# A change to a kernel

A Trainium2 kernel in Tile. Each change is traced through the code before it is run; then its result is given, and at the end why.

## The inputs

From the reference program:

~~~python
D_MODEL = 1024
BATCH = 1
SEQ = 512
DEPTH = 1
PLE_DIM = 256
DN_HEADS = 4
DN_HEAD_DIM = 128
DN_WIDTH = DN_HEADS * DN_HEAD_DIM
CONV_WIDTH = 4
CHUNK = 64
DA_HEADS = 4
DA_HEAD_DIM = 64
DA_V_DIM = 2 * DA_HEAD_DIM
DA_QK_WIDTH = DA_HEADS * 2 * DA_HEAD_DIM
DA_WIDTH = DA_HEADS * DA_V_DIM
Q_BLOCK = 128
N_GROUPS = 4
EXPERTS_PER_GROUP = 4
N_EXPERTS = N_GROUPS * EXPERTS_PER_GROUP
TOP_K_IN_GROUP = 2
EXPERT_FF = 256
IN_SIZES = (3 * DN_WIDTH, DN_WIDTH, DN_HEADS, DN_HEADS, DA_QK_WIDTH, DA_QK_WIDTH, DA_WIDTH, 2 * D_MODEL)
IN_DIM = sum(IN_SIZES)
LN_EPS = 1e-5
RMS_EPS = 1e-6
kernel_name = 'hybrid_deltanet_diffattn_hmoe_deepnorm'
_first_inputs = setup_inputs
_narrow_inputs = setup_inputs
~~~

The reference program's inputs, by name, type and shape:

~~~text
x: float32 [1, 512, 1024]
p: float32 [1, 1, 512, 256]
emb_ln_g: float32 [1024]
emb_ln_b: float32 [1024]
w_in: float32 [1, 1024, 5640]
b_in: float32 [1, 5640]
conv_w: float32 [1, 4, 1536]
dn_a_log: float32 [1, 4]
dn_dt_bias: float32 [1, 4]
dn_norm_w: float32 [1, 128]
w_dn_o: float32 [1, 512, 1024]
da_lq1: float32 [1, 64]
da_lk1: float32 [1, 64]
da_lq2: float32 [1, 64]
da_lk2: float32 [1, 64]
da_subln_w: float32 [1, 128]
w_da_o: float32 [1, 512, 1024]
w_out: float32 [1, 1024, 1024]
ln1_g: float32 [1, 1024]
ln1_b: float32 [1, 1024]
w_router_group: float32 [1, 1024, 4]
b_router_group: float32 [1, 4]
w_router_expert: float32 [1, 1024, 16]
b_router_expert: float32 [1, 16]
w_exp_gate: float32 [1, 16, 1024, 256]
w_exp_up: float32 [1, 16, 1024, 256]
w_exp_down: float32 [1, 16, 256, 1024]
w_ple_gate: float32 [1, 1024, 1024]
b_ple_gate: float32 [1, 1024]
w_ple_proj: float32 [1, 256, 1024]
ln2_g: float32 [1, 1024]
ln2_b: float32 [1, 1024]
~~~

## The kernel

This version passes the check below. Parts that the changes do not touch are left out, as marked.

~~~python
import math
from contextlib import ExitStack, contextmanager
import concourse.bass as bass
import concourse.tile as tile
from concourse import mybir
from concourse._compat import with_exitstack
F32 = mybir.dt.float32
F32R = mybir.dt.float32r
BF16 = mybir.dt.bfloat16
I32 = mybir.dt.int32
AF = mybir.ActivationFunctionType
OP = mybir.AluOpType
AX = mybir.AxisListType
PSUM = bass.MemoryType.PSUM
DRAM = bass.MemoryType.DRAM
S = 512
D = 1024
NT = 4
NE = 16
# ... lines 20 to 25 left out
PW = 504
C_EMBG, C_EMBB, C_BIN, C_CONV, C_DNW, C_SUB = 0, 8, 16, 56, 104, 105
NCOL = 106
R_ALOG, R_DT, R_LQ, R_LK = 0, 4, 8, 136
R_BB, R_BPG = 264, 784
R_EG, R_EB, R_G1, R_B1, R_G2, R_B2 = 1828, 2852, 3876, 4900, 5924, 6948
NROW = 7972
K_ID, K_U, K_ONE, K_CAP, K_M1, K_M2, K_IOTA, K_PID = 0, 128, 256, 384, 512, 576, 640, 768
K_DESC = 773
K_DIST = 780
NCST = 780 + 512
# ... lines 37 to 43 stand in the diff
DEEP, FIRST = 2, 0
LOADS, SPLITS, PGL, AHEAD, PRE, LSLOPE, LMIN = 7, 3, 8, 3, 4, 0, 3
def steps(gen):
    for _ in gen:
        pass
def weave(main, side, per):
    n = 0
    live = True
    for _ in main:
        n += 1
        if live and n % per == 0:
            live = next(side, None) is not None
    for _ in side:
        pass
@with_exitstack
def block_kernel(ctx, tc, x, pT, wA, wB, wO, wM, wPG, wPP, wE, wD, cols, rows, consts, out):
    nc = tc.nc
    PE, DVE, ACT, POOL = nc.tensor, nc.vector, nc.scalar, nc.gpsimd
    cp = ctx.enter_context(tc.tile_pool(name="cp", bufs=1))
    bp = ctx.enter_context(tc.tile_pool(name="bp", bufs=NB))
    sp = ctx.enter_context(tc.tile_pool(name="sp", bufs=3))
    mps = ExitStack()
    mp = mps.enter_context(tc.tile_pool(name="mp", bufs=NM))
    pg = ctx.enter_context(tc.tile_pool(name="pg", bufs=3, space=PSUM))
    pt = ctx.enter_context(tc.tile_pool(name="pt", bufs=5, space=PSUM))
    dp = ctx.enter_context(tc.tile_pool(name="dp", bufs=1, space=DRAM))
    n_tiles = [0]
    mids = [mp]
    def nm(base):
        n_tiles[0] += 1
        return f"{base}_{n_tiles[0]}"
    def big(shape, dt=F32, name="big"):
        return bp.tile([128] + list(shape), dt, name=nm(name), tag="B")
    def mid(shape, dt=F32, name="mid"):
        return mids[-1].tile([128] + list(shape), dt, name=nm(name), tag="M")
    def small(w, dt=F32, name="small"):
        return cp.tile([128, w], dt, name=nm(name))
    def tiny(w, name, dt=F32):
        return sp.tile([128, w], dt, name=name, tag="tiny4")
    def bank(name="ps"):
        return pt.tile([128, 512], F32, name=nm(name), tag="T")
    def gbank(name="pg"):
        return pg.tile([128, 512], F32, name=nm(name), tag="G")
    def h4(ap):
        return ap.rearrange("p (h d) -> p h d", h=4)
    def bc(ap2, n):
        return ap2.rearrange("p (h o) -> p h o", o=1).to_broadcast([128, 4, n])
    def row_ap(off, n):
        return bass.AP(tensor=rows.tensor, offset=rows.offset + off, ap=[[0, 128], [1, n]])
    @contextmanager
    def strict(*engines):
# ... lines 95 to 97 left out
        for eng in engines:
            mine = [i for i in traced[n0:] if i.engine == eng.engine]
            for a_, b_ in zip(mine, mine[1:]):
                tc.add_manual_dep(b_, a_.name, mybir.DependencyInfo(mybir.DependencyClass.NoSync, mybir.DependencyReason.DATA),
# ... lines 102 to 116 left out
    warm = mid([512], BF16, name="warm")
    POOL.memset(warm, 0.0)
    wps = gbank("warmps")
    for _ in range(NWARM):
        PE.matmul(wps, warm[:, 0:128], warm, start=True, stop=True)
    cst = cp.tile([128, NKEEP], F32, name="cst")
    emb = big([2, 1024], name="emb")
    xt = [big([2, 1024], name="x") for _ in range(2)]
# ... lines 125 to 129 left out
    er, sel = mid([512], name="er")[:4], mid([512], name="sel")[:4]
    eh, el_, sr = (mid([512], F32R, name="es")[:4] for _ in range(3))
# ... lines 132 to 135 left out
        DVE.tensor_tensor(el_, er, eh.bitcast(F32), op=OP.subtract)
    def spread_emb(i):
        ps = bank("pse")
        sl = slice((i % 2) * 512, (i % 2 + 1) * 512)
        for j, part in enumerate((eh, el_)):
            PE.matmul(ps, sr[:, i * 128:(i + 1) * 128], part, start=j == 0, stop=j == 1)
        if EC[i] == "A":
            ACT.activation(emb[:, i // 2, sl], ps, AF.Copy)
        else:
            DVE.tensor_copy(emb[:, i // 2, sl], ps)
    col = cp.tile([128, NCOL], F32, name="col")
# ... lines 147 to 150 left out
    iota = cst[:, K_IOTA:K_IOTA + 128]
    pid = cst[:, K_PID:K_PID + 4]
    dummy = cst[:, K_PID + 4:K_PID + 5]
    desc = cst[:, K_DESC:K_DESC + 4]
    half = cp.tile([128, 32], F32, name="half")
    POOL.memset(half[:, :16], -0.5)
    POOL.memset(half[:, 16:], 0.5)
    junk = cp.tile([128, 128], F32, name="junk")
    def pool_pow(out_ap, in_ap, n, neg=True):
        e = half[:, 0:n] if neg else half[:, 16:16 + n]
        POOL.tensor_tensor(out_ap, in_ap, e, op=OP.pow)
    stream = [("PP", 0, wPP, [2, 1024])]
    for c in range(2):
        stream.append(("B", c, wB[c], [8, 260]))
    for c in range(12):
        stream.append(("A", c, wA[c], [8, 256]))
    for a in range(2):
        for j in range(2):
            stream.append(("A", 12 + 4 * a + 2 * j, wA[12 + 4 * a + 2 * j], [8, 256]))
            stream.append(("A", 13 + 4 * a + 2 * j, wA[13 + 4 * a + 2 * j], [8, 256]))
            stream.append(("O", (a, j), wO[a, j], [4, 512]))
    for c in range(4):
# ... lines 173 to 186 stand in the diff
    loads = []
    def flat(ap, nd):
        return ap if nd == 2 else ap.rearrange("p a b -> p (a b)")
    def load_to(n):
        while nload[0] < min(n, len(stream)):
            i = nload[0]
            k, _, src, shp = stream[i]
            raw[i] = big(shp, name="w" + k)
            if i:
                nc.sync.dma_start(flat(raw[i], 3), flat(src, 3))
            else:
# ... lines 198 to 204 stand in the diff
    def split_to(n, lo_eng=DVE):
        while nsplit[0] < min(n, 2 * len(stream)):
            i, j = divmod(nsplit[0], 2)
            k, _, _, shp = stream[i]
            load_to(i + 1)
            n2, w = shp[0] // 2, shp[1]
            r = raw[i][:, j * n2:(j + 1) * n2, :]
# ... lines 212 to 215 left out
            if j:
                raw.pop(i)
            nsplit[0] += 1
    def weights(kind, idx, loads=3, splits=2):
        n = where[kind, idx]
        n2 = stream[n][3][0] // 2
        load_to(n + 1 + loads)
        def get(k, sl=slice(None)):
            j, kk = divmod(k, n2)
            split_to(2 * n + j + 1 + splits)
            hl = parts[n, j]
            return hl[:, 0, kk, sl], hl[:, 1, kk, sl]
        return get
    def mm3(ps, n, term):
        for i in range(n):
            (lh, ll), (rh, rl) = term(i)
            PE.matmul(ps, lh, rh, start=i == 0, stop=False)
            PE.matmul(ps, lh, rl, start=False, stop=False)
            PE.matmul(ps, ll, rh, start=False, stop=i == n - 1)
            yield 1
    for ch in "prw01c32":
# ... lines 237 to 239 left out
        elif ch == "c":
            load_c0()
        elif ch == "p":
            nc.sync.dma_start(ptile, pT)
        elif ch == "w":
# ... lines 245 to 252 left out
    bb = [mid([260], name="bb") for _ in range(2)]
    for i in range(2):
        nc.sync.dma_start(bb[i], row_ap(R_BB + 260 * i, 260))
    ppd = dp.tile([S, D], F32, name="ppd")
# ... lines 257 to 261 left out
    def ple_proj():
        w = weights("PP", 0, loads=2, splits=0)
        po = [big([2, 1024], name="PPo") for _ in range(2)]
        for t in range(NT):
            tq = slice(t * 128, (t + 1) * 128)
            for nh in range(2):
                ps = gbank()
                sl = slice(nh * 512, (nh + 1) * 512)
                yield from mm3(ps, 2, lambda k: ((pth[:, k, tq], ptl[:, k, tq]), w(k, sl)))
                ACT.activation(po[t // 2][:, t % 2, sl], ps, AF.Copy, scale=0.5 / ALPHA)
            nc.sync.dma_start(ppd[tq, :], po[t // 2][:, t % 2, :])
    hTh = [big([4, 512], F32R, name="hTh") for _ in range(2)]
    hTl = [big([4, 512], F32R, name="hTl") for _ in range(2)]
    h0d = dp.tile([S, D], F32, name="h0d")
# ... lines 276 to 286 left out
    def affine(ht, mu, r, gb):
        DVE.scalar_tensor_tensor(ht, ht, mu, gb[:, 0, :], op0=OP.subtract, op1=OP.mult)
        DVE.scalar_tensor_tensor(ht, ht, r, gb[:, 1, :], op0=OP.mult, op1=OP.add)
    def norm_rows(ht, r, gb, eps=LN_EPS):
        affine(ht, row_stats(ht, r, eps), r, gb)
    def turn_rows(ht, hh, hl, tq):
        for kk in range(2):
            ps = bank("psh")
            for k in range(4):
                PE.transpose(ps[:, k * 128:(k + 1) * 128], ht[:, (kk * 4 + k) * 128:(kk * 4 + k + 1) * 128], ident)
            ACT.activation(hh[kk][:, :, tq], h4(ps), AF.Copy)
            DVE.tensor_tensor(hl[kk][:, :, tq], h4(ps), hh[kk][:, :, tq].bitcast(F32), op=OP.subtract)
# ... lines 299 to 304 left out
    def turn0(t):
        turn_rows(x_rows(t), hTh, hTl, slice(t * 128, (t + 1) * 128))
# ... lines 307 to 309 left out
    def cut0(t):
        return tuple(v[:, t:t + 1] for v in (nmu0, ss0, rstd0))
    def sums0(t):
        nmu, ss, rs = cut0(t)
        z = mus[t] = big([1024], name="z0")
        ACT.activation(z, x_rows(t), AF.Copy, accum_out=nmu)
        DVE.tensor_scalar(nmu, nmu, -1.0 / D, None, op0=OP.mult)
    def squares0(t):
        nmu, ss, rs = cut0(t)
        ACT.activation(mus[t], x_rows(t), AF.Square, bias=nmu, accum_out=ss)
        DVE.tensor_scalar(ss, ss, 1.0 / D, LN_EPS, op0=OP.mult, op1=OP.add)
        pool_pow(rs, ss, 1)
        DVE.tensor_tensor(nmu, nmu, rs, op=OP.mult)
    def bias0(t):
        nmu, _, rs = cut0(t)
        DVE.scalar_tensor_tensor(nmu, mus[t], -1.0, rs, op0=OP.mult, op1=OP.mult)
    def white0(t):
        nmu, _, rs = cut0(t)
        ACT.activation(x_rows(t), x_rows(t), AF.Identity, bias=nmu, scale=rs)
    def hk(k):
        return hTh[k // 4][:, k % 4, :], hTl[k // 4][:, k % 4, :]
    def cut(pair, tq):
        return pair[0][:, tq], pair[1][:, tq]
    ple = ple_proj()
    def ple_steps(n):
        for _ in range(n):
            next(ple, None)
    VB = big([4, 520], name="VB")
    def vda(c, t):
        w = weights("B", c)
        ps = gbank()
        tq = slice(t * 128, (t + 1) * 128)
        steps(mm3(ps[:, :260], 8, lambda k: (cut(hk(k), tq), w(k))))
        DVE.tensor_tensor(VB[:, t, c * 260:(c + 1) * 260], ps[:, :260], bb[c], op=OP.add)
    def token(k):
        eng = POOL if k[-1] == "P" else DVE
        c, n = k[0], int(k.rstrip("P")[1:] or 0)
        if c == "E":
            split_emb()
        elif c == "e":
            spread_emb(n)
        elif c == "m":
            mus[n] = stats0(n)
        elif c == "p":
            split_p(eng)
        elif c == "s":
            split_to(n, eng)
        elif c == "a":
            affine(x_rows(n), mus[n], rstd0[:, n:n + 1], emb)
        elif c == "l":
            ple_steps(n)
        elif c == "u":
            sums0(n)
        elif c == "q":
            squares0(n)
        elif c == "k":
            bias0(n)
        elif c == "w":
            white0(n)
        elif c in "gb":
            eng.tensor_tensor(x_rows(n), x_rows(n), emb[:, c == "b", :], op=OP.mult if c == "g" else OP.add)
        elif c == "t":
            turn0(n)
        elif c == "v":
            vda(n // 10, n % 10)
    HEAD = "E0 pP s2 e1 m0 e3 e2 e0 l1 l1 u1 l1 l1 l1 a0 l1 q1 l1 m3 l1 t0 w1 l1 l1 a3 l1 g1P s3 b1P s4 l99 t3 v00 t1 m2 v13 v11 a2 v01 l1 v03 t2 v10 v02 v12"
    with strict(PE, DVE, ACT, POOL):
        for k in HEAD.split():
            token(k)
    for t in range(NT):
        keep0(t)
    bw3, dnw, nbq, hb, ndum = (small(n, name="k") for n in (12, 2, 4, 16, 1))
    eal = small(4, name="eal")
    with behind(DVE):
# ... lines 384 to 388 left out
        DVE.tensor_scalar(ndum, dummy, -1.0, None, op0=OP.mult)
    with behind(ACT):
        ACT.activation(eal, rw[:, R_ALOG:R_ALOG + 4], AF.Exp)
    def proj(c, use):
        w = weights("A", c)
        for i in range(2):
            ps = gbank()
            yield from mm3(ps, 8, lambda k: (w(k, slice(i * 128, (i + 1) * 128)), hk(k)))
# ... lines 397 to 399 left out
    def conv_to(dst, b0):
        def use(b, ps):
            pad = mid([515], name="pad")
            POOL.memset(pad[:, 0:3], 0.0)
            w = [col[:, C_CONV + 4 * b + j:C_CONV + 4 * b + j + 1] for j in range(4)]
            ACT.activation(pad[:, 3:515], ps, AF.Identity, bias=bcol(b))
            acc = mid([512], name="acc")
            ACT.activation(acc, ps, AF.Identity, bias=bw3[:, b:b + 1], scale=w[3])
            for j in range(3):
                DVE.scalar_tensor_tensor(acc, pad[:, j:j + 512], w[j], acc, op0=OP.mult, op1=OP.add)
            th = mid([512], name="th")
            ACT.activation(th, acc, AF.Tanh, scale=0.5)
            DVE.scalar_tensor_tensor(dst[:, b - b0, :], th, 1.0, acc, op0=OP.add, op1=OP.mult)
# ... lines 413 to 419 left out
    b2 = cp.tile([128, 4, 4], F32, name="b2")
    ACT.activation(b2, VB[:, :, 256:260], AF.Tanh, scale=0.5)
    DVE.tensor_scalar(b2, b2, 1.0, 0.5, op0=OP.add, op1=OP.mult)
    ax = cp.tile([128, 4, 4], F32, name="ax")
    DVE.tensor_tensor(ax, VB[:, :, 516:520],
                      rw[:, R_DT:R_DT + 4].rearrange("p (o h) -> p o h", o=1).to_broadcast([128, 4, 4]), op=OP.add)
    aa = cp.tile([128, 4, 4], F32, name="aa")
    DVE.scalar_tensor_tensor(aa, ax, -1.0, ax, op0=OP.mult, op1=OP.max)
    ACT.activation(aa, aa, AF.Exp, scale=-1.0)
    DVE.tensor_scalar(aa, aa, 1.0, None, op0=OP.add)
    ACT.activation(aa, aa, AF.Ln)
    gg = cp.tile([128, 4, 4], F32, name="gg")
    DVE.scalar_tensor_tensor(gg, ax, 0.0, aa, op0=OP.max, op1=OP.add)
    DVE.scalar_tensor_tensor(gg, gg, -1.0, eal.rearrange("p (o h) -> p o h", o=1).to_broadcast([128, 4, 4]),
# ... lines 434 to 436 left out
    oeps, ww, nw, sv = (small(16, name="s") for _ in range(4))
    b2f = b2.rearrange("p a b -> p (a b)")
    PT = big([4, 4, 128], name="PT")
    AT = big([4, 4, 128], name="AT")
    X = big([4, 4, 128], name="X")
# ... lines 442 to 445 left out
    PBd = dp.tile([4, 4, 4, 32, 32], F32, name="PBd")
    XBd = dp.tile([4, 4, 4, 32, 32], F32, name="XBd")
    def hcol(a, c, h):
        return a[:, c * 4 + h:c * 4 + h + 1]
    def prep_k():
# ... lines 451 to 472 left out
        DVE.tensor_tensor(ww, rc, b2f, op=OP.mult)
        DVE.tensor_scalar(nw, ww, -1.0, None, op0=OP.mult)
        DVE.tensor_scalar(se, se, 0.25, None, op0=OP.mult)
        pool_pow(sv, se, 16, neg=False)
        yield 1
        for c in range(4):
            tk = slice(c * 128, (c + 1) * 128)
            psr = bank("psr")
            for h in range(4):
                PE.matmul(psr[:, h * 128:(h + 1) * 128], g2[:, c * 4 + h:c * 4 + h + 1].to_broadcast([128, 128]), upper,
                          start=True, stop=True)
            E = AT[:, c]
# ... lines 485 to 526 left out
    def zgate(b, ps):
        zb = mid([512], name="zb")
        ACT.activation(zb, ps, AF.Identity, bias=bcol(b))
        th = mid([512], name="zth")
        ACT.activation(th, zb, AF.Tanh, scale=0.5)
# ... lines 532 to 542 left out
    def inverse():
# ... lines 544 to 552 left out
        for c in range(4):
            tk = slice(c * 128, (c + 1) * 128)
# ... lines 555 to 558 left out
            DVE.transpose(T[:, c].rearrange("p a b -> p (a b)"), X[:, c].rearrange("p a b -> p (a b)"))
# ... lines 560 to 566 left out
        mk = cst[:, K_M1:K_M1 + 64].rearrange("p (o n s) -> p o n s", o=1, n=2).to_broadcast([128, 4, 2, 32])
        Zs = []
        for c in range(4):
# ... lines 570 to 572 left out
            Z = mid([4, 128], name="Z")
            POOL.memset(Z, 0.0)
            DVE.tensor_tensor(ev(Z), q4(pz[:, 0:256]), mk, op=OP.mult)
            Zs.append(Z)
            yield 1
        for c in range(4):
            Z, Xc, Tc = Zs[c], X[:, c], T[:, c]
# ... lines 580 to 587 left out
        for c in range(4):
# ... lines 589 to 591 left out
            Z = mid([4, 64], name="Z2")
            ACT.activation(Z[64:128].rearrange("p h s -> p (h s)"), pz[64:128, 0:256], AF.Copy)
            Zs.append(Z)
            yield 1
        for c in range(4):
            px = bank("px")
            for h in range(4):
                PE.matmul(px[0:64, h * 64:(h + 1) * 64], Zs[c][64:128, h, :], X[64:128, c, h, 64:128], start=True, stop=True)
            ACT.activation(X[0:64, c, :, 64:128], px[0:64, 0:256].rearrange("p (h s) -> p h s", h=4), AF.Copy)
            yield 1
    def scan():
        ST = None
        for c in range(4):
            tk = slice(c * 128, (c + 1) * 128)
            c4 = slice(c * 4, c * 4 + 4)
# ... lines 607 to 609 left out
            vs = mid([4, 128], name="vs")
# ... lines 611 to 622 left out
            for h in range(4):
                PE.matmul(py[:, h * 128:(h + 1) * 128], X[:, c, h, :], vs[:, h, :], start=True, stop=True)
            vt = mid([4, 128], name="vt")
            DVE.tensor_tensor(vt, h4(py), bc(ww[:, c4], 128), op=OP.mult)
            yield 1
            if c < 3:
# ... lines 629 to 631 left out
                SN = mid([4, 128], name="ST")
# ... lines 633 to 638 left out
            if c:
# ... lines 640 to 642 left out
                os_ = mid([4, 128], name="os")
# ... lines 644 to 663 left out
    def split_o(c, po):
        tk = slice(c * 128, (c + 1) * 128)
        oh, ol = OHL[0]
        f = mid([4, 128], name="of")
# ... lines 668 to 684 left out
    ltm = mid([2, 64], name="ltm")
    lqk = mid([256], name="lqk")
# ... lines 687 to 689 left out
    DVE.tensor_reduce(lsum[:, 0:2], ltm, axis=AX.X, op=OP.add)
# ... lines 691 to 698 left out
    LO, HI = slice(0, 64), slice(64, 128)
    def attention():
        OHL[1] = (big([4, 512], F32R, name="AH"), big([4, 512], F32R, name="AL"))
        st = {}
        def prep(h):
            q, k = QA[:, h, :], KA[:, h, :]
            kl = mid([512], F32R, name="kl")
            for m, (own, other) in enumerate(((LO, HI), (HI, LO))):
                qs, ks = mid([512], F32R, name="qs"), mid([512], F32R, name="ks")
# ... lines 708 to 710 left out
                POOL.tensor_copy(ks[other], ks[own])
# ... lines 712 to 715 left out
        def score(i):
            h, qt = divmod(i, 4)
            n = (qt + 1) * 128
            tq = slice(qt * 128, (qt + 1) * 128)
# ... lines 720 to 722 left out
            for m, own in enumerate((LO, HI)):
                qs, ks = st["q", h, m], st["k", h, m]
                ps = bank("psc")
                PE.matmul(ps[:, :n], qs[:, tq], ks[:, :n], start=True, stop=False)
                PE.matmul(ps[:, :n], qs[own, tq], kl[own, :n], start=False, stop=True)
                tt = mid([512], name="tt")
# ... lines 729 to 732 left out
                P01.append(tt)
# ... lines 734 to 737 left out
        def turn(i):
            qt = i % 4
            a = st.pop(("a", i))
# ... lines 741 to 743 left out
            aT = mid([512], name="aT")
            ACT.activation(aT[:, :(qt + 1) * 128], ps[:, :(qt + 1) * 128], AF.Copy)
            st["aT", i] = aT
        def value(i):
# ... lines 748 to 750 left out
            po, aT = st["po", h], st.pop(("aT", i))
# ... lines 752 to 755 left out
            if qt == 3:
# ... lines 757 to 764 left out
                on = mid([4, 128], name="on")
                DVE.tensor_tensor(on, h4(po), bc(r4, 128), op=OP.mult)
                st["on", h] = on
        def finish(h):
            on = st.pop(("on", h))
            ps = bank("pot")
            for t in range(4):
                PE.transpose(ps[:, t * 128:(t + 1) * 128], on[:, t, :], ident)
            oh, ol = OHL[1][0][:, h, :], OHL[1][1][:, h, :]
            f = mid([512], name="of")
            DVE.tensor_scalar(f, ps, dnw[:, 1:2], None, op0=OP.mult)
            ACT.activation(oh, ps, AF.Copy, scale=dnw[:, 1:2])
            DVE.tensor_tensor(ol, f, oh.bitcast(F32), op=OP.subtract)
        prep(0)
        for i in range(19):
# ... lines 780 to 790 left out
            if i >= 6 and (i - 6) % 4 == 0:
                finish((i - 6) // 4)
                yield 1
    M1 = [big([4, 512], name="M1") for _ in range(2)]
    MHL = {}
    def mixing(a):
        for j in range(2):
            ths = []
            def gate(b, ps):
                th = mid([512], name="gth")
                ACT.activation(th, ps, AF.Tanh, bias=hb[:, b - 24:b - 23], scale=0.5)
                ths.append(th)
            for jj in range(2):
                yield from proj(12 + 4 * a + 2 * j + jj, gate)
            w = weights("O", (a, j))
            xh, xl = OHL[a]
            for i in range(4):
                ps = gbank()
                sl = slice(i * 128, (i + 1) * 128)
                yield from mm3(ps, 4, lambda k: (w(k, sl), (xh[:, k, :], xl[:, k, :])))
                m1 = M1[j][:, i, :]
                if a == 0:
                    DVE.scalar_tensor_tensor(m1, ths[i], 1.0, ps, op0=OP.add, op1=OP.mult)
                else:
                    DVE.scalar_tensor_tensor(ths[i], ths[i], 1.0, ps, op0=OP.add, op1=OP.mult)
                    DVE.tensor_tensor(m1, m1, ths[i], op=OP.add)
                    mh, ml = MHL[0][j][:, i, :], MHL[1][j][:, i, :]
                    ACT.activation(mh, m1, AF.Copy)
                    DVE.tensor_tensor(ml, m1, mh.bitcast(F32), op=OP.subtract)
    weave(mixing(0), attention(), 2)
# ... lines 821 to 832 stand in the diff
    h1d = dp.tile([S, D], F32, name="h1d")
    H1H = [big([4, 512], F32R, name="H1H") for _ in range(2)]
    H1L = [big([4, 512], F32R, name="H1L") for _ in range(2)]
    rstd1 = small(4, name="rstd1")
# ... lines 837 to 843 stand in the diff
        tq = slice(t * 128, (t + 1) * 128)
        ps = gbank()
        w = [weights("M", 2 * nh + i, loads=4, splits=3) for i in range(2)]
        steps(mm3(ps, 8, lambda k: (cut(two(MH, ML, k), tq), w[k // 4](k % 4))))
        s1 = h1[t // 2][:, t % 2, nh * 512:(nh + 1) * 512]
        DVE.scalar_tensor_tensor(s1, ps, 0.5 / ALPHA, s1, op0=OP.mult, op1=OP.add)
    def ln1_rows(t):
        tq = slice(t * 128, (t + 1) * 128)
# ... lines 852 to 858 stand in the diff
        n = PGW[c]
        c0 = sum(PGW[:c])
        w = weights("PG", c, loads=PGL)
        tq = slice(t * 128, (t + 1) * 128)
        ps = gbank()
        steps(mm3(ps[:, :n], 8, lambda k: (cut(two(H1H, H1L, k), tq), w(k, slice(0, n)))))
        o = 20 if c == 0 else 0
        if c == 0:
            DVE.tensor_tensor(LG[:, t, :], ps[:, :20], bpg[:, 0:20], op=OP.add)
        return ps, n, o, c0
    def gate_p_use(c, t, ps, n, o, c0):
        xb = mid([262], name="xb")
        d0 = c0 + o - 20
        e0 = d0 - PW * (c // 2)
        pp = PP[c // 2][:, t, e0:e0 + n - o]
# ... lines 874 to 883 stand in the diff
    for i, p_ in enumerate(PP):
        nc.sync.dma_start(p_, ppd[:, PW * i:PW + (D - PW) * i].rearrange("(t p) d -> p t d", p=128))
    for t in range(NT):
        wout(1, t)
        ln1_rows(t)
        if t >= 1:
            ln1_turn(t - 1)
    RT = {}
    def route():
        def t3(n, name, dt=F32):
            return cp.tile([128, 4, n], dt, name=nm(name))
        def t1(name):
            return cp.tile([128, 4], F32, name=nm(name))
        def b3(a, n):
            return a.rearrange("p (t o) -> p t o", o=1).to_broadcast([128, 4, n])
        descb = desc.rearrange("p (o e) -> p o e", o=1).to_broadcast([128, 4, 4])
        def first_max(src, name):
            m = t1(name + "m")
            DVE.tensor_reduce(m, src, axis=AX.X, op=OP.max)
            q = t3(4, name + "q")
            DVE.tensor_tensor(q, src, b3(m, 4), op=OP.is_equal)
            DVE.tensor_tensor(q, q, descb, op=OP.mult)
# ... lines 906 to 914 stand in the diff
        gs = t1("gs")
        DVE.tensor_reduce(gs, ex, axis=AX.X, op=OP.add)
        DVE.tensor_scalar(gs, gs, 2.0 * ALPHA, None, op0=OP.mult)
        gv = t1("gv")
        DVE.reciprocal(gv, gs)
        pr = cp.tile([128, 4, 4, 4], F32, name="rpr")
        l4 = t3(4, "l4")
        for t in range(4):
# ... lines 923 to 931 stand in the diff
        den = t1("den")
        DVE.tensor_scalar(den, x2, 1.0, None, op0=OP.add)
        DVE.reciprocal(den, den)
        W12 = cp.tile([128, 8], F32, name="W12")
        DVE.tensor_tensor(W12[:, 0:4], gv, den, op=OP.mult)
        DVE.tensor_tensor(W12[:, 4:8], W12[:, 0:4], x2, op=OP.mult)
        R = cp.tile([128, 8, 48], F32, name="Rr")
        mx = cp.tile([128, 4, 16], BF16, name="mx")
        for c, o_ in enumerate((o1, o2)):
            for t in range(4):
                DVE.tensor_tensor(R[:, c * 4 + t, 32:48].rearrange("p (g e) -> p g e", g=4),
                                  og[:, t, :].rearrange("p (g o) -> p g o", o=1).to_broadcast([128, 4, 4]),
                                  o_[:, t, :].rearrange("p (o e) -> p o e", o=1).to_broadcast([128, 4, 4]), op=OP.mult)
        DVE.tensor_tensor(mx, R[:, 0:4, 32:48], R[:, 4:8, 32:48], op=OP.add)
        ob = cp.tile([128, 128], BF16, name="ob")
        ub = cp.tile([128, 128], BF16, name="ub")
# ... lines 948 to 951 left out
        pp = bank("ppos")
        PE.matmul(pp[:, 0:64], ub, mx.rearrange("p a b -> p (a b)"), start=True, stop=False)
        for t in range(3):
            PE.matmul(pp[:, (t + 1) * 16:64], ob, mx[:, t:t + 1, :].to_broadcast([128, 3 - t, 16]), start=False, stop=t == 2)
        pc = bank("pcnt")
        for t in range(4):
            PE.matmul(pc[:, 0:16], ob, mx[:, t, :], start=t == 0, stop=t == 3)
        for c in range(2):
            DVE.tensor_tensor(R[:, c * 4:c * 4 + 4, 0:16], R[:, c * 4:c * 4 + 4, 32:48],
# ... lines 961 to 968 stand in the diff
        DVE.tensor_copy(cn[:, 0:16], pc[:, 0:16])
        DVE.tensor_reduce(cn[:, 16:17], cn[:, 0:16], axis=AX.X, op=OP.max)
        ci = cp.tile([128, 17], I32, name="ci")
        DVE.tensor_copy(ci, cn)
        RT["n"], RT["R"], RT["pos"] = ci, R, pos
        yield 1
        RT["g"], RT["s"], RT["w"] = slots(0)
    def slots(b):
        pos = RT["pos"]
        if b:
            pos = sp.tile([128, 8], F32, name="posb", bufs=1)
            DVE.tensor_scalar(pos, RT["pos"], -128.0 * b, None, op0=OP.add)
        pi = bank("pidx")
        for c in range(8):
# ... lines 983 to 1005 stand in the diff
        for kk in range(2):
            ps = bank("psx")
            for k in range(4):
                PE.transpose(ps[:, k * 128:(k + 1) * 128], xr[:, (kk * 4 + k) * 128:(kk * 4 + k + 1) * 128], ident)
            ks = slice(kk * 4, kk * 4 + 4)
            ACT.activation(xT[:, 0, ks, :], h4(ps), AF.Copy)
            if split:
                DVE.tensor_tensor(xT[:, 1, ks, :], h4(ps), xT[:, 0, ks, :].bitcast(F32), op=OP.subtract)
        return xT
    def up(xT, gu, mmul, th=None):
        ps = gbank("pup")
        steps(mmul(ps, 8, lambda k: ((xT[:, 0, k, :], xT[:, 1, k, :]), gu(k))))
        th = mid([512], name="eth") if th is None else th
        ACT.activation(th[:, :256], ps[:, :256], AF.Tanh, scale=0.5)
        DVE.scalar_tensor_tensor(th[:, :256], th[:, :256], 1.0, ps[:, :256], op0=OP.add, op1=OP.mult)
        DVE.tensor_tensor(th[:, 256:], th[:, :256], ps[:, 256:], op=OP.mult)
        return th
    def turn_h(th, split, hT=None):
        ps = bank("psf")
        for f in range(2):
            PE.transpose(ps[:, f * 128:(f + 1) * 128], th[:, 256 + f * 128:256 + (f + 1) * 128], ident)
        hT = mid([2, 2, 128], F32R if split else F32, name="hT") if hT is None else hT
        p3 = ps[:, :256].rearrange("p (k d) -> p k d", k=2)
        ACT.activation(hT[:, 0], p3, AF.Copy)
        if split:
            DVE.tensor_tensor(hT[:, 1], p3, hT[:, 0].bitcast(F32), op=OP.subtract)
        return hT
    def down(hT, dw, wcol, idxs, mmul, keep=None, y=None):
        y = half_slot("y") if keep is None and y is None else y
        for nh in range(2):
            ps = gbank("pdn")
            sl = slice(nh * 512, (nh + 1) * 512)
            steps(mmul(ps, 2, lambda f: ((hT[:, 0, f, :], hT[:, 1, f, :]), dw(f, sl))))
            if keep is not None:
                ACT.activation(keep[:, 0, sl], ps, AF.Copy, scale=wcol)
                DVE.scalar_tensor_tensor(keep[:, 1, sl], ps, wcol, keep[:, 0, sl].bitcast(F32), op0=OP.mult, op1=OP.subtract)
                continue
# ... lines 1043 to 1050 stand in the diff
        gate_p_use(0, t, *gate_p(0, t))
    ln1_turn(3)
    q = gate_p(1, 0)
    p3 = gate_p(0, 3)
    rt = route()
    next(rt)
    gate_p_use(1, 0, *q)
# ... lines 1058 to 1060 left out
        gate_p_use(1, t, *q[t - 1])
    units = [(1, 3)] + [(c, t) for c in (2, 3) for t in range(NT)]
    def unit():
        if units:
            c, t = units.pop(0)
            gate_p_use(c, t, *gate_p(c, t))
    unit()
# ... lines 1068 to 1095 stand in the diff
            PE.matmul(ps, l, r, start=i == 0, stop=i == n - 1)
            yield 1
    def beyond():
        top = nc.values_load(RT["n"][:1, 16:17], min_val=0, max_val=S)
        with tc.If(top > 128):
            gd = dp.tile([3, 128, 16], I32, name="ovg")
            sd = dp.tile([3, 128, 16], I32, name="ovs")
            wd = dp.tile([3, 128, 16], F32, name="ovw")
            for b in range(1, 4):
                tg, ts_, tw = slots(b)
                nc.sync.dma_start(gd[b - 1], tg)
                nc.sync.dma_start(sd[b - 1], ts_)
                nc.sync.dma_start(wd[b - 1], tw)
# ... lines 1109 to 1115 stand in the diff
                for b in range(1, 4):
                    with tc.If(cnt > 128 * b):
                        nc.sync.dma_start(ig, gd[b - 1, :, bass.ds(e, 1)])
                        nc.sync.dma_start(is_, sd[b - 1, :, bass.ds(e, 1)])
                        nc.sync.dma_start(iw, wd[b - 1, :, bass.ds(e, 1)])
# ... lines 1121 to 1162 stand in the diff
                                  stop=e == LAST[1] and i == 1)
                DVE.tensor_tensor_reduce(r[:, sl], ps, r[:, sl], scale=1.0, scalar=0.0, op0=OP.add, op1=OP.add,
                                         accum_out=rs[:, nh:nh + 1])
            nmu, ss, sd, nb = (sp.tile([128, 1], F32, name=n) for n in ("nmu", "ss", "sd", "nb"))
            DVE.tensor_scalar(nmu, rs[:, 0:1], rs[:, 1:2], -1.0 / D, op0=OP.add, op1=OP.mult)
            z = big([1024], name="z")
            ACT.activation(z, r, AF.Square, bias=nmu, accum_out=ss)
            DVE.tensor_scalar(ss, ss, 1.0 / D, LN_EPS / ALPHA ** 2, op0=OP.mult, op1=OP.add)
            pool_pow(sd, ss, 1)
            DVE.tensor_tensor(nb, nmu, sd, op=OP.mult)
            ACT.activation(z, r, AF.Identity, bias=nb, scale=sd)
            for eng, sl in ((DVE, slice(0, CUT)), (POOL, slice(CUT, D))):
                eng.tensor_tensor(z[:, sl], z[:, sl], ln2[:, 0, sl], op=OP.mult)
                eng.tensor_tensor(z[:, sl], z[:, sl], ln2[:, 1, sl], op=OP.add)
            nc.sync.dma_start(out[t * 128:(t + 1) * 128, :], z)
    finish()
    beyond()
def lay_out(i):
# ... lines 1181 to 1195 left out
    wM = np.stack([kblk(wo[kh * 512:(kh + 1) * 512, nh * 512:(nh + 1) * 512]) for nh in range(2) for kh in range(2)])
# ... lines 1197 to 1199 left out
    for j, n in enumerate(PGW):
# ... lines 1201 to 1205 left out
    wD = a["w_exp_down"][0].reshape(16, 2, 128, 1024).transpose(0, 2, 1, 3)
# ... lines 1207 to 1212 left out
    for n, s in enumerate(bstart):
        cols[:, C_BIN + n] = bi[s:s + 128]
    for n, s in enumerate(cstart):
# ... lines 1216 to 1230 left out
    cst[:, K_CAP:K_CAP + 128] = np.where(p <= j, 0.0, -BIG)
# ... lines 1232 to 1239 left out
    cst[:, K_DIST:K_DIST + 512] = np.where(dist >= 0, dist, BIG)
    arrays = {
        "x": a["x"].reshape(S, D), "pT": a["p"].reshape(S, 256).T.reshape(2, 128, S).transpose(1, 0, 2),
        "wA": wA, "wB": wB, "wO": wO, "wM": wM, "wPG": wPG, "wPP": wPP, "wE": wE, "wD": wD,
        "cols": cols, "rows": rows, "consts": cst}
    return {k: np.ascontiguousarray(v) for k, v in arrays.items()}
_ARGS = ["x", "pT", "wA", "wB", "wO", "wM", "wPG", "wPP", "wE", "wD", "cols", "rows", "consts"]
def kernel(**inputs):
# ... lines 1248 to 1253 left out
    out = nc.dram_tensor("out", (S, D), F32, kind="ExternalOutput").ap()
# ... lines 1255 to 1257 left out
    return r.results[0]["out"].reshape(1, S, D)
~~~

## The check

Each version is built for the chip and then run in the instruction-level simulator with its race detector on. The run must end, and the outputs must be finite and agree with the reference within bounds. A version can fail by a data race, a semaphore race, a deadlock, NaN or inf, wrong values, a read of memory that it has not written, or a refusal by the build. The simulator fills memory that was never written with NaN and refuses most reads of bytes that still belong to an earlier tile. Tile gives a tile its slot at its first write; tiles of one tag take their slots in the order in which the code first writes them, while other ready work may be reordered; a deadlock over slots is found when the kernel is built. The race detector takes semaphore waits and drains, with what follows from them, as order. Queue order serves between TensorE's matmuls and transposes, except in the row-tile case below; on another engine it does not order a compute instruction's write after an earlier compute instruction's read, whatever the distance. It also counts as data races, when nothing orders them, two engines on one PSUM bank and 32-partition quadrant, reads included; two matmuls from different row tiles of one tiling mode into one bank and quadrant; and two Pool instructions in which different Q7 cores both read or both write the same 16 partitions, the cores being counted from each operand's start partition. A wait on an engine's compute instruction covers its earlier compute instructions. Most reads of SBUF or PSUM bytes last written under another tensor's name are refused, padding included.

## Change 1, to the kernel above

~~~diff
--- before.py
+++ after.py
@@ -37,7 +37,9 @@
 NKEEP = 780
 NB, NM, NM2, NX, NY = 19, 16, 7, 3, 2
 UE = 4
-IFE, ALLL = 15, 0
+ORD = tuple(4 * g + i for i in range(4) for g in range(4))
+IFE, IY0 = 15, 13
+FAR = 2048.0
 KEEPR = 0
 PREPAT = 0
 POOLS = []
@@ -173,14 +175,14 @@
         stream.append(("M", c, wM[c], [4, 512]))
     for c in range(3):
         stream.append(("PG", c, wPG[c], [8, 262]))
-    for e in range(NE):
+    for n, e in enumerate(ORD):
         stream.append(("E", (e, 0), wE[e, 0], [4, 512]))
         stream.append(("E", (e, 1), wE[e, 1], [4, 512]))
-        if 0 < e:
-            stream.append(("D", e - 1, wD[e - 1], [2, 1024]))
-        if e == UE - 1:
+        if n:
+            stream.append(("D", ORD[n - 1], wD[ORD[n - 1]], [2, 1024]))
+        if n == UE - 1:
             stream.append(("PG", 3, wPG[3], [8, 262]))
-    stream.append(("D", NE - 1, wD[NE - 1], [2, 1024]))
+    stream.append(("D", ORD[-1], wD[ORD[-1]], [2, 1024]))
     where = {(k, i): n for n, (k, i, _, _) in enumerate(stream)}
     raw, parts = {}, {}
     nload, nsplit = [0], [0]
@@ -198,7 +200,7 @@
                 for j in range(2):
                     nc.sync.dma_start(raw[i][:, j], src[:, j])
             loads.append(nc.cur_bb.bb.instructions[-1])
-            if i >= where["E", (FIRST, 0)]:
+            if i >= where["E", (ORD[0], 0)]:
                 tc.add_manual_dep(loads[i], loads[i - DEEP].name,
                                   mybir.DependencyInfo(mybir.DependencyClass.Sync, mybir.DependencyReason.DATA), reason="few loads in flight")
             nload[0] += 1
@@ -821,12 +823,23 @@
     h1 = [big([2, 1024], name="h1") for _ in range(2)]
     for t in range(NT):
         nc.sync.dma_start(h1[t // 2][:, t % 2, :], h0d[t * 128:(t + 1) * 128, :])
+    yd = dp.tile([2 * S, D], F32, name="yd")
+    zero = mid([512], name="zero")
+    POOL.memset(zero, 0.0)
+    def clear_planes(z):
+        for i in range(4):
+            nc.sync.dma_start(yd.rearrange("(p a) (b d) -> p (a b) d", p=128, b=2)[:, i * 4:(i + 1) * 4],
+                              z.rearrange("p (o d) -> p o d", o=1).to_broadcast([128, 4, 512]))
+    clear_planes(zero)
     for k in range(2):
         MHL[k] = [big([4, 512], F32R, name="MHL") for _ in range(2)]
     steps(mixing(1))
     mps.close()
     mids.append(ctx.enter_context(tc.tile_pool(name="mq", bufs=NM2)))
     hp = ctx.enter_context(tc.tile_pool(name="hp", bufs=2))
+    XR = [hp.tile([128, 1024], F32, name=f"xr{i}", tag=f"xr{i}", bufs=1) for i in range(NX)]
+    for xr in XR:
+        POOL.memset(xr, 0.0)
     MH, ML = MHL[0], MHL[1]
     ln1 = big([2, 1024], name="ln1")
     nc.sync.dma_start(ln1.rearrange("p a b -> p (a b)"), row_ap(R_G1, 2048))
@@ -837,7 +850,6 @@
     bpg = small(1044, name="bpg")
     nc.sync.dma_start(bpg, row_ap(R_BPG, 1044))
     LG = cp.tile([128, 4, 20], F32, name="LG")
-    acc = dp.tile([S + 128, D], F32, name="acc")
     def two(hi, lo, k):
         return hi[k // 4][:, k % 4, :], lo[k // 4][:, k % 4, :]
     def wout(nh, t):
@@ -852,7 +864,6 @@
         ht = h1[t // 2][:, t % 2, :]
         norm_rows(ht, rstd1[:, t:t + 1], ln1, LN_EPS / ALPHA ** 2)
         nc.sync.dma_start(h1d[tq, :], ht)
-        nc.sync.dma_start(acc[tq, PW:], ht[:, PW:])
     def ln1_turn(t):
         turn_rows(h1[t // 2][:, t % 2, :], H1H, H1L, slice(t * 128, (t + 1) * 128))
     def gate_p(c, t):
@@ -874,10 +885,8 @@
         DVE.tensor_tensor(xb[:, :n - o], ps[:, o:n], bpg[:, c0 + o:c0 + n], op=OP.add)
         ACT.activation(xb[:, :n - o], xb[:, :n - o], AF.Tanh, scale=0.5)
         DVE.scalar_tensor_tensor(pp, xb[:, :n - o], 1.0, pp, op0=OP.add, op1=OP.mult)
-        if c < 2:
-            DVE.tensor_tensor(pp, h1[t // 2][:, t % 2, d0:d0 + n - o], pp, op=OP.add)
-        if c == 1:
-            nc.sync.dma_start(acc[t * 128:(t + 1) * 128, 0:PW], PP[0][:, t, :])
+        hs = h1[t // 2][:, t % 2, d0:d0 + n - o]
+        (DVE if c < 2 else POOL).tensor_tensor(hs, hs, pp, op=OP.add)
     for t in range(NT):
         wout(0, t)
     PP = [big([4, PW], name="PP"), big([4, D - PW], name="PP")]
@@ -906,9 +915,9 @@
             f = t1(name + "f")
             DVE.tensor_reduce(f, q, axis=AX.X, op=OP.max)
             DVE.tensor_tensor(q, q, b3(f, 4), op=OP.is_equal)
-            return m, q
+            return m, q, f
         rl = LG[:, :, 0:4]
-        m, og = first_max(rl, "rg")
+        m, og, _ = first_max(rl, "rg")
         ex = t3(4, "ex")
         DVE.tensor_tensor(ex, rl, b3(m, 4), op=OP.subtract)
         ACT.activation(ex, ex, AF.Exp)
@@ -923,9 +932,9 @@
             DVE.tensor_tensor(pr[:, t], LG[:, t, 4:20].rearrange("p (g e) -> p g e", g=4),
                               og[:, t, :].rearrange("p (g o) -> p g o", o=1).to_broadcast([128, 4, 4]), op=OP.mult)
             DVE.tensor_reduce(l4[:, t, :], pr[:, t].rearrange("p g e -> p e g"), axis=AX.X, op=OP.add)
-        m1, o1 = first_max(l4, "r1")
+        m1, o1, f1 = first_max(l4, "r1")
         DVE.scalar_tensor_tensor(l4, o1, -BIG, l4, op0=OP.mult, op1=OP.add)
-        m2, o2 = first_max(l4, "r2")
+        m2, o2, f2 = first_max(l4, "r2")
         x2 = t1("x2")
         DVE.tensor_tensor(x2, m2, m1, op=OP.subtract)
         ACT.activation(x2, x2, AF.Exp)
@@ -961,8 +970,12 @@
                               pp[:, 0:64].rearrange("p (t e) -> p t e", t=4), op=OP.mult)
         pos = cp.tile([128, 8], F32, name="pos")
         DVE.tensor_reduce(pos, R[:, :, 0:16], axis=AX.X, op=OP.add)
-        for c in range(2):
-            DVE.tensor_tensor(R[:, c * 4:c * 4 + 4, 0:16], R[:, c * 4:c * 4 + 4, 32:48], b3(pid, 16), op=OP.mult)
+        rid = cp.tile([128, 8], F32, name="rid")
+        for c, (a_, b_) in enumerate(((f1, f2), (f2, f1))):
+            r_ = rid[:, c * 4:c * 4 + 4]
+            DVE.tensor_tensor(r_, a_, b_, op=OP.is_lt)
+            DVE.scalar_tensor_tensor(r_, r_, float(S), pid, op0=OP.mult, op1=OP.add)
+            DVE.tensor_tensor(R[:, c * 4:c * 4 + 4, 0:16], R[:, c * 4:c * 4 + 4, 32:48], b3(r_, 16), op=OP.mult)
         DVE.tensor_tensor(R[:, :, 16:32], R[:, :, 32:48],
                           W12.rearrange("p (t o) -> p t o", o=1).to_broadcast([128, 8, 16]), op=OP.mult)
         cn = cp.tile([128, 17], F32, name="cn")
@@ -983,23 +996,27 @@
             oh = sp.tile([128, 128], F32, name="oh", tag="oh")
             DVE.tensor_scalar(oh, iota, pos[:, c:c + 1], None, op0=OP.is_equal)
             PE.matmul(pi[:, 0:48], oh, RT["R"][:, c, :], start=c == 0, stop=c == 7)
+        tf = cp.tile([128, 16], F32, name=nm("tf"))
+        DVE.tensor_scalar(tf, pi[:, 32:48], -FAR, FAR, op0=OP.mult, op1=OP.add)
+        DVE.tensor_tensor(tf, tf, pi[:, 0:16], op=OP.add)
+        to = cp.tile([128, 16], F32, name=nm("to"))
+        DVE.tensor_scalar(to, pi[:, 0:16], float(S), -float(S), op0=OP.is_ge, op1=OP.mult)
+        DVE.tensor_tensor(to, to, tf, op=OP.add)
         tg = cp.tile([128, 16], I32, name=nm("tg"))
-        DVE.tensor_copy(tg, pi[:, 0:16])
+        DVE.tensor_copy(tg, to)
         tw = cp.tile([128, 16], F32, name=nm("tw"))
         DVE.tensor_copy(tw, pi[:, 16:32])
-        tf = cp.tile([128, 16], F32, name=nm("tf"))
-        DVE.tensor_scalar(tf, pi[:, 32:48], ndum, dummy, op0=OP.mult, op1=OP.add)
-        DVE.tensor_tensor(tf, tf, pi[:, 0:16], op=OP.add)
         ts_ = cp.tile([128, 16], I32, name=nm("ts"))
         DVE.tensor_copy(ts_, tf)
         if not b:
-            RT["row"] = tf
+            RT["row"] = to
         return tg, ts_, tw
     def half_slot(name):
-        return hp.tile([128, 1024], F32, name=nm(name), tag=name, bufs=NX if name == "xr" else NY)
-    def gather(idxg, xr=None):
-        xr = half_slot("xr") if xr is None else xr
-        POOL.indirect_dma_start(out=xr, out_offset=None, in_=h1d, in_offset=bass.IndirectOffsetOnAxis(ap=idxg, axis=0))
+        return hp.tile([128, 1024], F32, name=nm(name), tag=name, bufs=NY)
+    def gather(idxg, n):
+        xr = XR[n % NX]
+        POOL.indirect_dma_start(out=xr, out_offset=None, in_=h1d, in_offset=bass.IndirectOffsetOnAxis(ap=idxg, axis=0),
+                                bounds_check=S - 1, oob_is_err=False)
         return xr
     def turn_x(xr, split, xT=None):
         xT = big([2, 8, 128], F32R if split else F32, name="xT") if xT is None else xT
@@ -1043,8 +1060,8 @@
             ACT.activation(y[:, sl], ps, AF.Copy, scale=wcol)
         if keep is not None:
             return
-        POOL.indirect_dma_start(out=acc, out_offset=bass.IndirectOffsetOnAxis(ap=idxs, axis=0), in_=y, in_offset=None,
-                                compute_op=OP.add)
+        POOL.indirect_dma_start(out=yd, out_offset=bass.IndirectOffsetOnAxis(ap=idxs, axis=0), in_=y, in_offset=None,
+                                bounds_check=2 * S - 1, oob_is_err=False)
     def ecol(n, e):
         return RT[n][:, e:e + 1]
     for t in range(3):
@@ -1068,28 +1085,26 @@
     next(rt)
     q = gate_p(*units[0])
     steps(rt)
-    rows_of = {e: gather(ecol("g", e)) for e in range(AHEAD)}
+    rows_of = {n: gather(ecol("g", ORD[n]), n) for n in range(AHEAD)}
     gate_p_use(*units.pop(0), *q)
     for _ in range(PRE - 1):
         unit()
-    zero = mid([512], name="zero")
-    POOL.memset(zero, 0.0)
-    for i in range(2):
-        nc.sync.dma_start(acc[S:S + 128, i * 512:(i + 1) * 512], zero)
     xTs = {0: turn_x(rows_of.pop(0), True)}
     hTs = {}
     def ahead(e):
         return max(LOADS - int(e * LSLOPE), LMIN)
-    def finish_expert(e):
-        down(hTs.pop(e), weights("D", e, loads=ahead(e), splits=SPLITS), ecol("w", e), ecol("s", e), mm3)
+    def finish_expert(n):
+        e = ORD[n]
+        down(hTs.pop(n), weights("D", e, loads=ahead(n), splits=SPLITS), ecol("w", e), ecol("s", e), mm3)
     LAST = (NE - 2, NE - 1)
     to_row, ykeep = {}, {}
-    def keep_expert(e):
-        to_row[e] = big([4, 128], F32R, name="to_row")
-        ykeep[e] = big([2, 1024], F32R, name="ykeep")
+    def keep_expert(n):
+        e = ORD[n]
+        to_row[n] = big([4, 128], F32R, name="to_row")
+        ykeep[n] = big([2, 1024], F32R, name="ykeep")
         for t in range(NT):
-            DVE.tensor_scalar(to_row[e][:, t, :], iota, 128.0 * t, RT["row"][:, e:e + 1], op0=OP.add, op1=OP.is_equal)
-        down(hTs.pop(e), weights("D", e), ecol("w", e), None, mm3, keep=ykeep[e])
+            DVE.tensor_scalar(to_row[n][:, t, :], iota, 128.0 * t, RT["row"][:, e:e + 1], op0=OP.add, op1=OP.is_equal)
+        down(hTs.pop(n), weights("D", e), ecol("w", e), None, mm3, keep=ykeep[n])
     def mm1(ps, n, term):
         for i in range(n):
             (l, _), (r, _) = term(i)
@@ -1109,7 +1124,10 @@
             we = [big([4, 512], name="we") for _ in range(2)]
             wd_ = big([2, 1024], name="wd")
             xT, th, hT = big([2, 8, 128], name="xT"), mid([512], name="eth"), mid([2, 2, 128], name="hT")
-            xr, y = half_slot("xr"), half_slot("y")
+            y = half_slot("y")
+            zero = mid([512], name="zero")
+            POOL.memset(zero, 0.0)
+            clear_planes(zero)
             ig, is_, iw = tiny(1, "ig", I32), tiny(1, "is", I32), tiny(1, "iw")
             with tc.For_i(0, NE, 1) as e:
                 cnt = nc.values_load(RT["n"][:1, bass.ds(e, 1)], min_val=0, max_val=S)
@@ -1121,42 +1139,55 @@
                         for kh in range(2):
                             nc.sync.dma_start(flat(we[kh], 3), wE[bass.ds(e, 1), kh].rearrange("o p a b -> (o p) (a b)"))
                         nc.sync.dma_start(flat(wd_, 3), wD[bass.ds(e, 1)].rearrange("o p a b -> (o p) (a b)"))
-                        turn_x(gather(ig, xr), False, xT)
+                        turn_x(gather(ig, 0), False, xT)
                         up(xT, lambda k: (we[k // 4][:, k % 4, :], None), mm1, th)
                         turn_h(th, False, hT)
                         down(hT, lambda f, sl: (wd_[:, f, sl], None), iw, is_, mm1, y=y)
-            finish()
-    for e in range(NE):
-        if e + AHEAD < NE:
-            rows_of[e + AHEAD] = gather(ecol("g", e + AHEAD))
-        if e == IFE:
-            at = [big([2, 1024], name="at") for _ in range(2)]
+            finish(False)
+    def add_plane(i):
+        at = [big([2, 1024], name="at") for _ in range(2)]
+        for t in range(NT):
+            a_, r = at[t // 2][:, t % 2, :], h1[t // 2][:, t % 2, :]
+            nc.sync.dma_start(a_, yd[i * S + t * 128:i * S + (t + 1) * 128, :])
+            cut_ = 512 if i else 0
+            if cut_:
+                DVE.tensor_tensor(r[:, :cut_], r[:, :cut_], a_[:, :cut_], op=OP.add)
+            POOL.tensor_tensor(r[:, cut_:], r[:, cut_:], a_[:, cut_:], op=OP.add)
+    for n, e in enumerate(ORD):
+        if n + AHEAD < NE:
+            rows_of[n + AHEAD] = gather(ecol("g", ORD[n + AHEAD]), n + AHEAD)
+        if n == IY0:
+            add_plane(0)
+        if n == IFE:
             ln2 = big([2, 1024], name="ln2")
-        gus = [weights("E", (e, i), loads=ahead(e), splits=SPLITS) for i in range(2)]
-        th = up(xTs.pop(e), lambda k: gus[k // 4](k % 4), mm3)
-        if e + 1 < NE:
-            xTs[e + 1] = turn_x(rows_of.pop(e + 1), True)
-        if e - 1 in LAST:
-            keep_expert(e - 1)
-        elif e:
-            finish_expert(e - 1)
-        hTs[e] = turn_h(th, True)
-        if e >= UE:
+        gus = [weights("E", (e, i), loads=ahead(n), splits=SPLITS) for i in range(2)]
+        th = up(xTs.pop(n), lambda k: gus[k // 4](k % 4), mm3)
+        if n + 1 < NE:
+            xTs[n + 1] = turn_x(rows_of.pop(n + 1), True)
+        if n - 1 in LAST:
+            keep_expert(n - 1)
+        elif n:
+            finish_expert(n - 1)
+        hTs[n] = turn_h(th, True)
+        if n >= UE:
             unit()
+    add_plane(1)
     keep_expert(NE - 1)
     nc.sync.dma_start(ln2.rearrange("p a b -> p (a b)"), row_ap(R_G2, 2048))
     CUT = 704
-    def finish():
+    def finish(first=True):
+        if not first:
+            for i in range(2):
+                add_plane(i)
         for t in range(NT):
-            r = at[t // 2][:, t % 2, :]
-            nc.sync.dma_start(r, acc[t * 128:(t + 1) * 128, :])
-            POOL.tensor_tensor(r[:, PW:], r[:, PW:], PP[1][:, t, :], op=OP.add)
-        for t in range(NT):
-            r = at[t // 2][:, t % 2, :]
+            r = h1[t // 2][:, t % 2, :]
             rs = sp.tile([128, 2], F32, name="rs")
             for nh in range(2):
+                sl = slice(nh * 512, (nh + 1) * 512)
+                if not first:
+                    DVE.tensor_reduce(rs[:, nh:nh + 1], r[:, sl], axis=AX.X, op=OP.add)
+                    continue
                 ps = bank("plast")
-                sl = slice(nh * 512, (nh + 1) * 512)
                 for e in LAST:
                     for i in range(2):
                         PE.matmul(ps, to_row[e][:, t, :], ykeep[e][:, i, sl], start=e == LAST[0] and i == 0,
~~~

### Trace

1. Hunks in order.
- Constants: `ORD` = 0,4,8,12,1,5,…,15; `IY0` = 13; `FAR` = 2048; `ALLL` removed.
- `stream`: experts listed in `ORD` order; `PG` 3 still follows n = 3.
- `load_to`: throttle starts at `E (0,0)`, the same index as before.
- New DRAM `yd` [1024,1024], cleared from mid tile `zero`; three lasting `XR` tiles in `hp`, set to 0 by POOL.
- `acc` and its store in `ln1_rows` removed.
- `gate_p_use`: gate product added in place into `h1` (tag B) for all four c.
- `first_max` also returns `f`; `rid` = token + 512·plane.
- `slots`: new `tf`, `to`; empty slots get index 2048.
- `gather` writes `XR[n % 3]`; gather and scatter carry bounds checks; the scatter no longer accumulates.
- `finish_expert`, `keep_expert` map n to `ORD[n]`.
- `beyond`: clears planes, calls `finish(False)`.
- `add_plane` (two `at` tiles, tag B) at n = 13 and after the loop; `finish` works on `h1`.

2. Clearing. `(p a) (b d) -> p (a b) d` gives [128,16,512]; i = 0..3 cover blocks 0–3 up to 12–15, so every byte of `yd` is written. The source repeats one row with step 0; the Trainium skill, "DMA: Bandwidth & Descriptors", allows a repeating source. `POOL.memset(zero, 0.0)` precedes the reads.

3. Planes. Is plane 0 complete at n = 13? `q * descb` and the maximum give a larger `f` for a lower index if `desc` descends; its values are left out. On that reading `is_lt` sends the higher in-group index to plane 1, so plane 0 receives only in-group indices 0..2, that is n = 0..11. `finish_expert(11)` is traced in trip 12, ahead of `add_plane(0)` in trip 13. Plane 1 is last scattered by `finish_expert(13)` in trip 14; n = 14, 15 (experts 11, 15) go through `ykeep`, and their rows stay zero. `add_plane(1)` follows the loop. At most one expert scatters into each row of `yd`.

4. Indices. Filled slot, token 200, plane 1: `pi[:,0:16]` = 712, `tf` = 712, `to` = −512 + 712 = 200. Empty slot: `tf` = `to` = 2048, above both `S - 1` and `2 * S - 1`, with `oob_is_err=False`. `to_row` compares against at most 127 + 384 = 511, so 2048 matches nothing. Each new DVE instruction has at most one PSUM input.

5. `XR` reuse. Trip 0 gathers n = 3 into `XR[0]`, already read by `turn_x(rows_of.pop(0))`. Trip 7 gathers 10 into `XR[1]`, read in trip 6. Trip 12 gathers 15 into `XR[0]`, read in trip 11. Skipped rows hold the memset zeros or earlier rows under the same name, and their weight `tw` is 0. `hp` keeps five 4 KiB slots.

6. In-place `h1`. Are the transposes traced before the additions? `ln1_turn(0..2)` and the `h1d` stores precede `gate_p_use(0, t)`; `ln1_turn(3)` precedes `p3 = gate_p(0, 3)`. For each t, all are accesses of one `h1` tile, which Tile orders with semaphores. POOL takes SBUF operands only.

7. Lifetimes in tag B, `NB` = 19. Before the change the last read of `h1` was unit (1,3). Now `finish` reads `h1[t // 2]`, so both tiles stay through the expert loop. The nine units run as: (1,3), (2,0), three more from `PRE - 1`, then (3,0)..(3,3) at the ends of trips 4..7. Until trip 7, `H1H` (2), `H1L` (2), `PP[1]` (1) and `h1` (2) are held: 7 slots, against 5 before.

8. The lines that allocate `parts[n, j]` are left out. The printed use `hl[:, 0, kk, sl]`, `hl[:, 1, kk, sl]` fixes the size: 2·2·512·4 = 8192 bytes, or 2·4·262·4 = 8384 for `PG`. Pool `bp` takes 19·8384 = 159,296 bytes and `mp` about 33,000. Tag M at that size, or three further such slots in `sp`, would pass the roughly 208 KiB usable. That leaves tag B as the only printed pool with slots of this size.

9. An ordinary trip, s = index of `E (e,0)`, previous `D` at s−1. The earlier `down` ends with `split_to(2(s−1)+1+1+3)` = 2s+3, so parts exist up to (s+1,0). `gus` calls `load_to(s+9)`: raw up to s+8. At k = 0, `split_to(2s+4)` asks for part (s+1,1). Tiles that cannot be freed first: raw s+1..s+8 (8) and `xT` (needs k = 6,7). Parts (s,0), (s,1), (s+1,0) can drain through matmuls k = 0..5. With the new tile: 10. Trips 1–3: 10 + 7 = 17. Trips 5–7 add the two `PG` 3 parts: 19, which just fits. After trip 7 only `h1` is held, so `at`, `ln2`, `to_row`, `ykeep` have room.

10. Trip 4 differs, since `PG` 3 lies between `D` and `E`: `D ORD[2]` = s−2, `PG 3` = s−1, `E (1,0)` = s. Trip 3's `down` ends with `split_to(2(s−2)+1+1+3)` = 2s+1: both `PG` 3 parts and (s,0) only. No unit runs in trip 3 (`n >= UE`). Trip 4 calls `load_to(s+9)`, then k = 0 asks first for part (s,1). Tag order puts raw s+8 before it. Held at that point:
- raw s..s+8: 9; each is released only by its own j = 1 split, which is (s,1) or later.
- `xT` of n = 4: 1; k = 2,3 read part (s,1).
- `PG` 3 parts: 2.
- step 7: 7.

The sum is 19, and part (s,1) is the twentieth.

11. Can reordering free one of the 19? Part (s,0) drains, but it is not in the count. `H1H`, `H1L`, `PP[1]` and the `PG` 3 parts are read by unit (3,3), whose `gbank()` tile follows `pup` of trips 5–7 in tag G. Those need `xT` tiles that come after part (s,1) in tag B. `h1` waits for `finish`. None can be released. Without `h1` the same count gives 17 + 1 = 18, within 19, which agrees with the passing version. The cycle comes from the two extra slots.

12. Remaining places. `finish(False)` starts from `h1`, which `tensor_tensor_reduce` has updated in place, adds freshly cleared planes and recomputes `rs`; no term is counted twice. `LAST` indexes `to_row` and `ykeep` by n on both sides. Whether `ALLL` is used in lines left out cannot be seen.

13. Weighing. Steps 2–6 and 12 close on values, written bytes and order. Steps 10–11 find 20 tiles of tag B needed against 19 slots in trip 4, on every schedule, because first writes within a tag keep code order. The count rests on the parts being tag B tiles, as step 8 derives from size, and its margin is one slot. The forecast is a deadlock over slots, found when the kernel is built and so met before any run-time fault.

Verdict before the run: it deadlocks (chance of passing: 17 in 100).

### Result

The version deadlocked.

~~~text
DeadlockException: Deadlock detected!
Tile sE_703_4820 (needed by I-4821, InstActivation from kernel.py::215) is waiting for a slot of tag 'B' of pool 'bp' (bufs=19); all of that tag's slots are held by H1H_529_3544, H1H_530_3545, H1L_531_3546, H1L_532_3547, PP_548_3678, h1_479_3111, h1_480_3112, sPG_686_4748, sPG_694_4780, wD_672_4679, wD_691_4776, wD_701_4817, wE_661_4619, wE_662_4621, wE_680_4716, wE_681_4718, wE_699_4813, wE_700_4815, xT_688_4761.
If the tiles on a line above must be live at the same time, raise bufs= for their tag or give some of them another tag.
  line 1286, in kernel: with _tile.TileContext(nc) as tc:
~~~

## Trying a fix

Step 10 found this fault: `sE_703` is its twentieth tile, part (s,1). The 19 holders are nine raw tiles (six wE, three wD), `xT_688`, two sPG and its seven long-held tiles, including `h1_479` and `h1_480`. One prefetched raw tile fewer supplies the missing slot without further SBUF.

~~~diff
--- before.py
+++ after.py
@@ -45,5 +45,5 @@
 POOLS = []
 DEEP, FIRST = 2, 0
-LOADS, SPLITS, PGL, AHEAD, PRE, LSLOPE, LMIN = 7, 3, 8, 3, 4, 0, 3
+LOADS, SPLITS, PGL, AHEAD, PRE, LSLOPE, LMIN = 6, 3, 8, 3, 4, 0, 3
 def steps(gen):
     for _ in gen:
~~~

In trip 4 the raw tiles end at s+7, so 18 tiles stand before part (s,1), which takes slot 19. Its split frees raw s, and part (s,0) drains through matmuls k = 0 and 1. Trips 5 to 7 then peak at 18. Space and arithmetic stay as they are. The margin is one slot, and a fault in the new gathers, planes or late tiles may have been hidden by the build's stop. Chance of passing: 83 in 100.

The patched version passed the check.

The run confirms that one raw tile fewer clears the deadlock and that the planes, indices and bounds checks, run together, pass; none was tested alone, and the patched version was not run on a chip. The patch cures the slot shortage and adds no wait. It gives up one tile of load lookahead in trips 0 to 13, though the count fails in trip 4; trips 14 and 15 reach the end of `stream` with either value. The forecast's margin of one slot is wrong for trip 4: the 18 held tiles and part (s,1) fill all 19 slots, so none is to spare there. Trips 5 to 7, at 18 with the new part, have one to spare. No other printed place needs mending.

## Why change 1 failed

A tile waits when all slots of its tag are held, and first writes within a tag keep code order. A wait whose holders are all released only behind the waiting tile can never be met.

The change sets this off by making `finish` read `h1[t // 2]`, which keeps both tiles through the expert loop. The same loads and splits stood in the passing kernel, but there `h1` was last read in unit (1,3), before the loop, and trip 4 had a slot to spare.

On a chip. The build stops while the instructions are being ordered, so no program exists and nothing reaches a chip.

The trace in hindsight. Step 10 decided it, and the list of held tiles bears its count out. Step 8 rested on left-out lines, inferring tag B from size; `sE` and `sPG` in the message confirm it.

Step 3 rested on the unprinted values of `desc`; the patched version keeps those lines and agrees with the reference in the simulator. The `ALLL` doubt of step 12 is settled, since tracing reached scheduling. Step 9's "19, which just fits" for trips 5–7 was not run: the failing build stopped in trip 4, and the patched version loads one raw tile fewer. No second fault showed.

To carry over. When a change moves a tile's last read past a loop that prefetches into the same pool tag, recount that tag's live tiles trip by trip against `bufs`. Include the trip where an extra stream item shifts the load and split counters.
